# A change to a kernel

A Trainium2 kernel in Tile for eight cores. Each change is traced through the code before it is run; then its result is given, and at the end why.

## The inputs

From the reference program:

~~~python
D_MODEL = 1024
BATCH = 1
SEQ = 1024
DEPTH = 1
CONV_CH = D_MODEL
CONV_WIDTH = 31
RET_HEADS = 4
RET_QK_DIM = 256
RET_V_DIM = 512
RET_QK = RET_HEADS * RET_QK_DIM
RET_V = RET_HEADS * RET_V_DIM
RET_CHUNK = 128
ROPE_BASE = 10000.0
NORM_EPS = 1e-6
LN_EPS = 1e-5
SPLIT_SIZES = (
    CONV_CH,
    CONV_CH,
    CONV_CH,
    RET_QK,
    RET_QK,
    RET_V,
    RET_V,
    D_MODEL,
    D_MODEL,
)
IN_COLS = int(sum(SPLIT_SIZES))
SPLIT_POINTS = tuple(int(s) for s in np.cumsum(SPLIT_SIZES)[:-1])
kernel_name = "hybrid_conformer_conv_retention_gated_block"
_first_inputs = setup_float32
_narrow_inputs = setup_float32
~~~

The reference program's inputs, by name, type and shape, before any split over the cores:

~~~text
x: bfloat16 [1, 1024, 1024]
norm_gain: bfloat16 [1, 1024]
w_in: bfloat16 [1, 1024, 11264]
conv_dw_w: bfloat16 [1, 31, 1024]
conv_dw_b: bfloat16 [1, 1024]
conv_ln_g: bfloat16 [1, 1024]
conv_ln_b: bfloat16 [1, 1024]
w_conv_proj: bfloat16 [1, 1024, 1024]
ret_gn_g: bfloat16 [1, 2048]
w_ret_proj: bfloat16 [1, 2048, 1024]
w_out: bfloat16 [1, 1024, 1024]
final_gain: bfloat16 [1024]
~~~

## The kernel

This version passes the check below.

~~~python
import numpy as np
import ml_dtypes
from concourse import bass, mybir
from concourse.kernels.custom_comms.operand import get_peer_info
from concourse.libnrt import ArmIdentity
F32 = mybir.dt.float32
BF16 = mybir.dt.bfloat16
ACT = mybir.ActivationFunctionType
ALU = mybir.AluOpType
P = 128
N_ARMS = 128
WARM = 26
O_VAL, O_GLU, O_AG, O_Q, O_K, O_V, O_R, O_GA, O_GB = (
    0, 1024, 2048, 3072, 4096, 5120, 7168, 9216, 10240)
def input_shard_spec():
    return {}
def _rope_tables():
    inv = 10000.0 ** (-np.arange(0, 256, 2, dtype=np.float64) / 256)
    t = np.zeros((8, P, 4, 512), np.float64)
    for r in range(8):
        half, head = r // 4, r % 4
        pos = half * 512 + np.arange(512, dtype=np.float64)
        ang = inv[:, None] * pos[None, :]
        lg = np.log1p(-np.exp2(-5.0 - head))
        up, dn = np.exp(lg * pos), np.exp(-lg * pos) / 16.0
        t[r, :, 0] = np.cos(ang) * up
        t[r, :, 1] = np.sin(ang) * up
        t[r, :, 2] = np.cos(ang) * dn
        t[r, :, 3] = np.sin(ang) * dn
    return t.astype(ml_dtypes.bfloat16)
def _const_bf():
    c = np.zeros((P, 128 + 128 + 32 + 8), np.float32)
    c[:, 0:128] = np.eye(128)
    c[:, 128:256] = (np.arange(128)[None, :] >= np.arange(128)[:, None])
    c[:, 256:288] = (np.arange(128)[:, None] % 32 == np.arange(32)[None, :])
    for tau in range(31):
        c[tau, 288 + tau // 4] = 0.5
    return c.astype(ml_dtypes.bfloat16)
def _const_f():
    c = np.zeros((P, 128 + 4 + 8 + 256), np.float32)
    c[:, 0:128] = np.eye(128)
    for tau in range(31):
        c[tau, 128 + tau % 4] = 1.0
    for r in range(8):
        c[:, 132 + r] = r // 4
    c[:, 268:396] = np.arange(128)[:, None] % 32 == np.arange(128)[None, :] % 32
    c[:, 140:268] = np.arange(128)[:, None] % 64 == np.arange(128)[None, :] % 64
    return c
def kernel(tc, ins, outs):
    nc = tc.nc
    x, w_in = ins["x"], ins["w_in"]
    out = outs[0]
    rope_d = nc.inline_tensor(_rope_tables(), name="ropetab")
    cbf_d = nc.inline_tensor(_const_bf(), name="cbf")
    cf_d = nc.inline_tensor(_const_f(), name="cfp")
    u_d = [nc.dram_tensor(f"u_scratch{b}", [P, 544], BF16) for b in range(2)]
    with tc.sbuf_pool(name="sb", bufs=1) as sb, tc.sbuf_pool(name="tmp", bufs=2) as tmp, \
            tc.psum_pool(name="ps", bufs=8) as psp, tc.manual_schedule():
        def T2(name, shape, dt=BF16):
            return sb.tile(shape, dt, name=name, tag="t2", bufs=15)
        def T4(name, shape, dt=BF16):
            return sb.tile(shape, dt, name=name, tag="t4", bufs=7)
        def psum(name="pp", dt=F32, n=512):
            return psp.tile([P, n], dt, name=name, tag="pp")
        cbf = sb.tile([P, 296], BF16, name="cbf")
        cf = sb.tile([P, 396], F32, name="cf")
        ng = sb.tile([8, P], BF16, name="ng")
        vec = sb.tile([18, P], BF16, name="vec")
        nc.scalar.dma_start(cbf[:], cbf_d[:, :])
        nc.scalar.dma_start(cf[:], cf_d[:, :])
        nc.gpsimd.dma_start(ng[:], ins["norm_gain"].rearrange("o (a b) -> (o a) b", a=8))
        sp_pid = nc.sync.partition_id()
        pool_pid = nc.gpsimd.partition_id()
        sp_half, sp_q = sp_pid // 4, sp_pid % 4
        pl_q = pool_pid % 4
        xt = [T2(f"x{t}", [P, 1024]) for t in range(4)]
        wk = T4("wk", [P, 8, 256])
        def xload(t):
            nc.sync.dma_start(xt[t][:], x[0, bass.ds(sp_half * 512 + t * 128, 128), :])
        xload(0)
        xload(1)
        for k0 in (0, 4):
            nc.sync.dma_start(wk[:, k0:k0 + 4, :],
                              w_in[0].rearrange("(k p) c -> p k c", p=P)[:, k0:k0 + 4, bass.ds(sp_q * 256 + O_K, 256)])
        xload(2)
        xload(3)
        xh = sb.tile([32, 1024], BF16, name="xh")
        xo = sb.tile([P, 1024], BF16, name="xo")
        cw = sb.tile([31, 256], BF16, name="cw")
        nc.gpsimd.dma_start(cw[:], ins["conv_dw_w"][0, :, bass.ds(pl_q * 256, 256)])
        cw7 = sb.tile([7, 256], BF16, name="cw7")
        nc.gpsimd.dma_start(cw7[:], ins["conv_dw_w"][0, 24:31, bass.ds(pl_q * 256, 256)])
        nc.gpsimd.dma_start(vec[0:8, :], ins["conv_ln_g"].rearrange("o (a b) -> (o a) b", a=8))
        nc.gpsimd.dma_start(vec[8:16, :], ins["conv_ln_b"].rearrange("o (a b) -> (o a) b", a=8))
        nc.gpsimd.dma_start(vec[16:18, :], ins["conv_dw_b"].rearrange("o (a b) -> (o a) b", b=128)[bass.ds(pl_q * 2, 2), :])
        gnb = sb.tile([P, 512], BF16, name="gnb")
        fg2 = sb.tile([P, 512], BF16, name="fg2")
        fg4 = sb.tile([P, 256], BF16, name="fg4")
        sp_last = [None]
        def after(second, first):
            tc.add_manual_dep(second.ins, first.ins.name,
                              mybir.DependencyInfo(mybir.DependencyClass.Sync, mybir.DependencyReason.DATA),
                              reason="keeps the queue free for the exchange")
        def w8(name):
            return sb.tile([P, 8, 512], BF16, name=name, tag="w8", bufs=9)
        def wload(off, cols, name):
            t = T4(name, [P, 8, 256]) if cols == 256 else w8(name)
            src = w_in[0].rearrange("(k p) c -> p k c", p=P)
            nc.sync.dma_start(t[:], src[:, :, bass.ds(sp_q * cols + off, cols)])
            return t
        def wblock(nm, src, j, k0=0):
            t = w8(f"{nm}{j}{k0}")
            sp_last[0] = nc.sync.dma_start(t[:], src.rearrange("(k p) c -> p k c", p=P)[:, k0:k0 + 8, j * 512:(j + 1) * 512])
            return t
        rope = T4("rope", [P, 4, 512])
        wv = w8("wv")
        for k0 in (0, 4):
            nc.sync.dma_start(wv[:, k0:k0 + 4, :],
                              w_in[0].rearrange("(k p) c -> p k c", p=P)[:, k0:k0 + 4, bass.ds(sp_q * 512 + O_V, 512)])
        nc.sync.dma_start(xh[:], x[0, bass.ds(sp_half * 480, 32), :])
        nc.sync.dma_start(rope[:], rope_d[bass.ds(sp_pid, 1), :, :, :].rearrange("o p a b -> (o p) a b"))
        wglu = wload(O_GLU, 256, "wglu")
        wval = wload(O_VAL, 256, "wval")
        wq = wload(O_Q, 256, "wq")
        for h in range(2):
            nc.sync.dma_start(xo[h * 64:(h + 1) * 64, :], x[0, bass.ds(sp_pid * 64 + 512 * h, 64), :])
        nc.sync.dma_start(gnb[:], ins["ret_gn_g"][0:1, bass.ds(sp_q * 512, 512)].to_broadcast([P, 512]))
        wag = [[wblock("wag", w_in[0][:, O_AG:O_AG + 1024], j)] for j in range(2)]
        wr = wload(O_R, 512, "wr")
        wga = [[wblock("wga", w_in[0][:, O_GA:O_GA + 1024], 0)], [w8("wga10")]]
        ident = cbf[:, 0:128]
        cmask = cbf[:, 128:256]
        dmask = cbf[:, 256:288]
        bsel = cbf[0:31, 288:296]
        identf = cf[:, 0:128]
        ones1 = sb.tile([P, P], BF16, name="ones1")
        nc.vector.memset(ones1[:], 1.0)
        half_m = sb.tile([P, 8], F32, name="halfm")
        nc.vector.memset(half_m[:, 0:8], -0.5)
        ones_col = sb.tile([P, 1], BF16, name="ones_col")
        nc.vector.memset(ones_col[:], 1.0 / 1024)
        ones_bf = sb.tile([P, P], BF16, name="ones_bf")
        nc.vector.memset(ones_bf[:], 1.0 / 1024)
        ones_f = sb.tile([P, P], F32, name="ones_f")
        nc.vector.memset(ones_f[:], 1.0)
        eps_t = sb.tile([P, 1], F32, name="eps_t")
        nc.vector.memset(eps_t[:], 1e-6)
        ident2 = sb.tile([P, P], BF16, name="ident2")
        nc.vector.tensor_add(ident2[:], ident, ident)
        warm = sb.tile([P, 1], F32, name="warm")
        nc.scalar.activation(warm[:], half_m[:, 0:1], ACT.Silu)
        r_recv = sb.tile([P, 2, 512], BF16, name="r_recv")
        nc.vector.memset(r_recv[:], 0.0)
        u_recv = sb.tile([P, 8, 128], BF16, name="u_recv")
        o_recv = sb.tile([P, 8, 256], BF16, name="o_recv")
        f_recv = sb.tile([P, 8, 512], BF16, name="f_recv")
        f_rest = sb.tile([P, 4, 1024], BF16, name="f_rest")
        with tc.collective(replica_groups=[list(range(8))], sems=12,
                           shared_outs=[r_recv[:], u_recv[:], o_recv[:], f_recv[:], f_rest[:]]) as cc:
            s_r, s_u, s_o = cc.sems[0:3]
            s_f0, s_f, s_loc = (cc.sems[3], cc.sems[11]), cc.sems[4:8], cc.sems[8:11]
            def rsqrt(dst, src, eps):
                t = tmp.tile([P, 1], F32, name="rs_t")
                n = src.shape[0]
                nc.gpsimd.tensor_scalar(t[0:n], src, eps, None, op0=ALU.add)
                nc.gpsimd.tensor_tensor(dst, t[0:n], half_m[0:n, 0:1], op=ALU.pow)
            ngc = sb.tile([P, 8], F32, name="ngc")
            vps = psum("vps", BF16, 1024)
            pst = [[psum("tp") for _ in range(2)] for _ in range(2)]
            for _ in range(WARM):
                nc.tensor.matmul(pst[0][0][:, 0:128], ones1[:], ones1[:], start=True, stop=True)
            nc.tensor.transpose(vps[:, 0:8], ng[:], cbf[0:8, 0:8])
            nc.vector.tensor_copy(ngc[:], vps[:, 0:8])
            hT = sb.tile([P, 8, 544], BF16, name="hT")
            hTo = sb.tile([P, 8, 128], BF16, name="hTo")
            ss = sb.tile([P, 16], F32, name="ss")
            rst = sb.tile([P, 8], F32, name="rst")
            diags = []
            jA = T2("jA", [P, 1024])
            jD = T2("jD", [P, 1024])
            def stat_v(src, col, rows=P):
                nc.vector.scalar_tensor_tensor(jD[0:rows, 0:512], src[:, 512:1024], 1.0 / 1024, src[:, 512:1024],
                                               op0=ALU.mult, op1=ALU.mult, accum_out=ss[0:rows, 2 * col + 1:2 * col + 2])
            def stat_s(src, col, rows=P):
                nc.scalar.activation(jA[0:rows, 0:512], src[:, 0:512], ACT.Square, scale=1.0 / 32,
                                     accum_out=ss[0:rows, 2 * col:2 * col + 1])
                t = tmp.tile([P, 1], F32, name="rs_s")
                nc.gpsimd.tensor_scalar(t[0:rows], ss[0:rows, 2 * col:2 * col + 1], ss[0:rows, 2 * col + 1:2 * col + 2], 1e-6,
                                        op0=ALU.add, op1=ALU.add)
                nc.gpsimd.tensor_tensor(rst[0:rows, col:col + 1], t[0:rows], half_m[0:rows, 0:1], op=ALU.pow)
            def stat(src, col, rows=P):
                stat_v(src, col, rows)
                stat_s(src, col, rows)
            def diag(col, rows=P):
                d = sb.tile([P, P], BF16, name=f"diag{col}")
                nc.vector.tensor_scalar(d[0:rows, 0:rows], cbf[0:rows, 0:rows], rst[0:rows, col:col + 1], None, op0=ALU.mult)
                return d
            def x_T(t, tp):
                for hb in range(2):
                    for k4 in range(4):
                        nc.tensor.matmul(tp[hb][:, k4 * 128:(k4 + 1) * 128], xt[t][:, (hb * 4 + k4) * 128:(hb * 4 + k4 + 1) * 128],
                                         ident, start=True, stop=True)
                c = slice(32 + t * 128, 160 + t * 128)
                nc.vector.tensor_tensor(hT[:, 0:4, c], tp[0][:].rearrange("p (k s) -> p k s", k=4),
                                        ngc[:, 0:4].unsqueeze(2).to_broadcast([P, 4, 128]), op=ALU.mult)
                for kt in range(4, 8):
                    nc.scalar.activation(hT[:, kt, c], tp[1][:, (kt - 4) * 128:(kt - 3) * 128], ACT.Copy, scale=ngc[:, kt:kt + 1])
            def k_mm(t, kts):
                c0, n = t * 128, 128
                for kt in kts:
                    for b in range(2):
                        nc.tensor.matmul(kp[b][:, c0:c0 + n], wk[:, kt, b * 128:(b + 1) * 128],
                                         hT[:, kt, 32 + c0:32 + c0 + n], start=kt == 0 and t == 0, stop=kt == 7, skip_group_check=True)
            lo, hi = range(4), range(4, 8)
            x_T(0, pst[0])
            x_T(1, pst[1])
            kp = [psum("proj") for _ in range(2)]
            for kts in (lo, hi):
                for t in (0, 1):
                    k_mm(t, kts)
            stat(xt[0][:], 0)
            stat_v(xt[1][:], 1)
            x_T(2, [psum("tp") for _ in range(2)])
            x_T(3, [psum("tp") for _ in range(2)])
            for t in (2, 3):
                k_mm(t, range(8))
            stat_s(xt[1][:], 1)
            for t in (2, 3):
                stat(xt[t][:], t)
            kraw = T2("raw", [P, 2, 512])
            for b in range(2):
                nc.scalar.copy(kraw[:, b, :], kp[b][:])
            stat(xh[:], 4, 32)
            pidcol = sb.tile([32, 1], F32, name="pidcol")
            nc.gpsimd.tensor_copy(pidcol[:], cf[0:32, bass.ds(pool_pid + 132, 1)])
            nc.gpsimd.tensor_tensor(rst[0:32, 4:5], rst[0:32, 4:5], pidcol[:], op=ALU.mult)
            amat = sb.tile([31, 8, 4, 32], BF16, name="amat")
            for j in range(4):
                nc.gpsimd.tensor_scalar(amat[:, :, j, :], cw[:].rearrange("p (g c) -> p g c", g=8), cf[0:31, 128 + j:129 + j],
                                        None, op0=ALU.mult)
            def proj_T(w, dst):
                for b in range(2):
                    ps = psum("proj")
                    for kt in range(8):
                        nc.tensor.matmul(ps[:], w[:, kt, b * 128:(b + 1) * 128], hT[:, kt, 32:544],
                                         start=kt == 0, stop=kt == 7)
                    nc.scalar.copy(dst[:, b, :], ps[:])
            def rope_apply(raw, ci, dst):
                a = T2("rope_a", [P, 2, 512])
                b = T2("rope_b", [P, 2, 512])
                nc.vector.tensor_mul(a[:], raw[:], rope[:, ci:ci + 1, :].to_broadcast([P, 2, 512]))
                nc.vector.tensor_mul(b[:], raw[:], rope[:, ci + 1:ci + 2, :].to_broadcast([P, 2, 512]))
                nc.vector.tensor_sub(dst[:, 0, :], a[:, 0, :], b[:, 1, :])
                nc.vector.tensor_add(dst[:, 1, :], a[:, 1, :], b[:, 0, :])
            kT = T2("kT", [P, 2, 512])
            v = T4("v", [P, 4, 512], BF16)
            ks = sb.tile([P, 4, 256], BF16, name="ks")
            snap = [T2(f"snap{t}", [P, 2, 512]) for t in range(4)]
            def v_mm(t, ps, kts):
                for kt in kts:
                    nc.tensor.matmul(ps[:], hT[:, kt, 32 + t * 128:32 + (t + 1) * 128], wv[:, kt, :],
                                     start=kt == 0, stop=kt == 7)
            def vproj(t, ps=None):
                if ps is None:
                    ps = psum("vps")
                    v_mm(t, ps, range(8))
                else:
                    v_mm(t, ps, range(4, 8))
                nc.scalar.activation(v[:, t, :], ps[:], ACT.Copy, scale=rst[:, t:t + 1])
            def by_half(widths):
                for arm in tc.SwitchCoreId([mybir.EngineType.PE], n=N_ARMS):
                    yield widths[arm.logical % 8 // 4]
            def state(t):
                def mm(w):
                    for b in range(2):
                        nc.tensor.matmul(ups[b][:, 0:w], ks[:, t, b * 128:(b + 1) * 128], v[:, t, 0:w], start=t == 0, stop=True,
                                         skip_group_check=True)
                if t == 3:
                    for w in by_half((512, 1)):
                        mm(w)
                else:
                    mm(512)
                for b in range(2):
                    if b == 0:
                        nc.scalar.copy(snap[t][:, b, :], ups[b][:])
                    else:
                        nc.vector.tensor_copy(snap[t][:, b, :], ups[b][:])
            vp = [psum("vps") for _ in range(2)]
            for t in range(2):
                v_mm(t, vp[t], range(4))
            vproj(0, vp[0])
            rps = psum("rowf")
            for t in range(4):
                d = diag(t)
                nc.tensor.matmul(rps[:, t * 128:(t + 1) * 128], ones1[:], d[:], start=True, stop=True)
            rbc = sb.tile([P, 544], BF16, name="rbc")
            nc.vector.tensor_copy(rbc[:, 32:544], rps[:])
            nc.vector.tensor_tensor(rope[:, 2:4, :], rope[:, 2:4, :], rbc[:, 32:544].unsqueeze(1).to_broadcast([P, 2, 512]), op=ALU.mult)
            vps = psum("vps", BF16, 1024)
            nc.tensor.transpose(vps[:, 0:18], vec[:], cbf[0:18, 0:18])
            vcol = sb.tile([P, 18], F32, name="vcol")
            for b in range(2):
                nc.tensor.transpose(vps[:, 32 + 8 * b:39 + 8 * b], cw7[:, b * 128:(b + 1) * 128], cbf[0:7, 0:7])
            nc.vector.tensor_copy(vcol[:], vps[:, 0:18])
            wt7 = sb.tile([P, 16], F32, name="wt7")
            nc.vector.tensor_scalar(wt7[:], vps[:, 32:48], 0.5, None, op0=ALU.mult)
            vproj(1, vp[1])
            rope_apply(kraw, 2, kT)
            dh = diag(4, 32)
            hps = psum("hps")
            for kt in range(8):
                nc.tensor.matmul(hps[:, kt * 32:(kt + 1) * 32], xh[:, kt * 128:(kt + 1) * 128], ident[0:32, 0:32],
                                 start=True, stop=True)
            vproj(2)
            stat(xo[:], 5)
            do = diag(5)
            kps = psum("kps", BF16, 1024)
            for t in range(4):
                for b in range(2):
                    nc.tensor.transpose(kps[:, t * 256 + b * 128:t * 256 + (b + 1) * 128], kT[:, b, t * 128:(t + 1) * 128], ident)
            nc.vector.tensor_copy(ks[:].rearrange("p t d -> p (t d)"), kps[:])
            wps = psum("wps")
            for g in range(8):
                nc.tensor.matmul(wps[:, g * 8:(g + 1) * 8], amat[:, g, :, :].rearrange("p j c -> p (j c)"), bsel, start=True, stop=True)
            wcol = sb.tile([P, 64], BF16, name="wcol")
            nc.vector.tensor_copy(wcol[:], wps[:, 0:64])
            nc.tensor.matmul(hps[:, 256:288], ones1[0:32, :], dh[0:32, 0:32], start=True, stop=True)
            nc.vector.tensor_copy(rbc[:, 0:32], hps[:, 256:288])
            nc.vector.tensor_tensor(hT[:, :, 0:32], hps[:, 0:256].rearrange("p (k s) -> p k s", k=8),
                                    ngc[:, 0:8].unsqueeze(2).to_broadcast([P, 8, 32]), op=ALU.mult)
            w4 = T4("w4", [P, 8, 6, 32], BF16)
            for g in range(8):
                nc.gpsimd.tensor_tensor(w4[:, g], wcol[:, g * 8:g * 8 + 6].unsqueeze(2).to_broadcast([P, 6, 32]),
                                        dmask.unsqueeze(1).to_broadcast([P, 6, 32]), op=ALU.mult)
            G = T4("G", [P, 4, 512], BF16)
            acc = T4("acc", [P, 2, 512], F32)
            ups = [psp.tile([P, 512], F32, name=f"ups{i}", tag="pp") for i in range(2)]
            vproj(3)
            u4 = [sb.tile([P, 4, 540], BF16, name=f"u4{b}") for b in range(2)]
            for b in range(2):
                nc.vector.memset(u4[b][96:128, :, 539:540], 0.0)
            wgb0 = w8("wgb0")
            us = []
            for b in range(2):
                u = tmp.tile([P, 544], BF16, name="u")
                us.append(u)
                pg = [psum("pg") for _ in range(2)]
                pv = [psum("pv") for _ in range(2)]
                for w, pp in ((wglu, pg), (wval, pv)):
                    for i in (1, 0):
                        for kt in range(8):
                            nc.tensor.matmul(pp[i][:, 0:272], w[:, kt, b * 128:(b + 1) * 128], hT[:, kt, i * 272:(i + 1) * 272],
                                             start=kt == 0, stop=kt == 7)
                        if b == 0 and w is wglu and i == 1:
                            state(0)
                    if (b, w) != (1, wval):
                        state(1 if b == 0 and w is wglu else 2 if b == 0 else 3)
                rows = [rbc[:, i * 272:(i + 1) * 272] for i in range(2)]
                gs, th = [], []
                for i in range(2):
                    gs.append(tmp.tile([P, 272], F32, name="gs"))
                    nc.vector.tensor_mul(gs[i][:], pg[i][:, 0:272], rows[i])
                    th.append(tmp.tile([P, 272], BF16, name="th"))
                    nc.scalar.activation(th[i][:], gs[i][:], ACT.Tanh, scale=0.5)
                for i in range(2):
                    nc.vector.scalar_tensor_tensor(gs[i][:], th[i][:], 1.0, pv[i][:, 0:272], op0=ALU.add, op1=ALU.mult)
                    nc.vector.tensor_mul(u[:, i * 272:(i + 1) * 272], gs[i][:], rows[i])
                nc.sync.dma_start(u_d[b][:, :], u[:])
                nc.sync.dma_start(wgb0[:, 4 * b:4 * b + 4, :],
                                  w_in[0].rearrange("(k p) c -> p k c", p=P)[:, 4 * b:4 * b + 4, O_GB:O_GB + 512])
                for j in range(4):
                    n = 540 if j < 3 else 539
                    nc.sync.dma_start(u4[b][32 * j:32 * j + 32, :, 0:n],
                                      u_d[b][:, :].rearrange("(g c) s -> c g s", c=32)[:, :, j + 2:j + 2 + n])
            def tap(b, j):
                if j == 0:
                    nc.scalar.activation(acc[:, b], us[b][:, 26:538], ACT.Identity, scale=wt7[:, 8 * b:8 * b + 1], bias=vcol[:, 16 + b:17 + b])
                else:
                    nc.vector.scalar_tensor_tensor(acc[:, b], us[b][:, 26 + j:538 + j], wt7[:, 8 * b + j:8 * b + j + 1], acc[:, b],
                                                   op0=ALU.mult, op1=ALU.add)
            tap(0, 0)
            nc.sync.dma_start(wga[1][0][:], w_in[0].rearrange("(k p) c -> p k c", p=P)[:, :, O_GA + 512:O_GA + 1024])
            wgb = [[wgb0], [wblock("wgb", w_in[0][:, O_GB:O_GB + 1024], 1)]]
            wcp = [[w8("wcp0")]]
            for hb in range(2):
                ops_ = psum("ops")
                for k4 in range(4):
                    kt = hb * 4 + k4
                    nc.tensor.matmul(ops_[:, k4 * 128:(k4 + 1) * 128], xo[:, kt * 128:(kt + 1) * 128], do[:], start=True, stop=True)
                nc.vector.tensor_tensor(hTo[:, hb * 4:hb * 4 + 4, :], ops_[:].rearrange("p (k s) -> p k s", k=4),
                                        ngc[:, hb * 4:hb * 4 + 4].unsqueeze(2).to_broadcast([P, 4, 128]), op=ALU.mult)
            qraw = T2("raw", [P, 2, 512])
            proj_T(wq, qraw)
            qT = T2("qT", [P, 2, 512])
            nc.vector.tensor_tensor(rope[:, 0:2, :], rope[:, 0:2, :], rbc[:, 32:544].unsqueeze(1).to_broadcast([P, 2, 512]), op=ALU.mult)
            tap(0, 1)
            tap(0, 2)
            rope_apply(qraw, 0, qT)
            tap(1, 0)
            for j in range(1, 5):
                tap(1, j)
                tap(0, j + 2)
            for j in (5, 6):
                tap(1, j)
            def proj_own(ws, rhs, kts, mid=None):
                for hb in range(2):
                    ps = psum("own")
                    for b4 in range(4):
                        if mid and (hb, b4) == (0, 2):
                            mid()
                        for kt in range(kts):
                            nc.tensor.matmul(ps[:, b4 * 128:(b4 + 1) * 128], ws[hb][kt // 8][:, kt % 8, b4 * 128:(b4 + 1) * 128], rhs(kt),
                                             start=kt == 0, stop=kt == kts - 1)
                    yield ps
            def gate(ws, func, scale, g, mid=None):
                for hb, ps in enumerate(proj_own(ws, lambda kt: hTo[:, kt, :], 8, mid)):
                    nc.scalar.activation(g[:, hb * 4:hb * 4 + 4, :], ps[:].rearrange("p (k s) -> p k s", k=4), func, scale=scale)
                    yield
            u_send = T2("u_send", [P, 8, 128])
            sag = T2("sag", [P, 8, 128])
            for _ in gate(wag, ACT.Silu, 1.0, sag):
                pass
            for arm in tc.SwitchCoreId([mybir.EngineType.Pool], n=N_ARMS):
                r = arm.logical % 8
                base = arm.logical - r
                if r < 4:
                    dst = ArmIdentity_of(base + r + 4)
                    peer = get_peer_info(arm.pa, dst)
                    cc.remote_dma(r_recv[:], snap[3][:], remote_sem=s_r, pid=peer.peer_pid,
                                  routing_id=peer.peer_routing_id, dma_engine_mask=peer.peer_dma_mask)
                else:
                    src = ArmIdentity_of(base + r - 4)
                    peer = get_peer_info(src, arm.pa)
                    cc.wait_inc(s_r, bin(peer.peer_dma_mask).count("1"), acquire=[r_recv[:]])
            for b in range(2):
                ps = psum("cps")
                for t4 in range(6):
                    for gg in range(4):
                        g = 4 * b + gg
                        nc.tensor.matmul(ps[32 * gg:32 * gg + 32, :], w4[:, g, t4, :], u4[b][:, gg, 4 * t4:4 * t4 + 512],
                                         start=t4 == 0, stop=t4 == 5, tile_position=(0, 32 * gg), skip_group_check=True)
                u_evac = nc.vector.tensor_tensor(u_send[:].rearrange("p r (b s) -> p r b s", b=2)[:, :, b, :],
                                                 ps[:].rearrange("p (r s) -> p r s", r=8),
                                                 acc[:, b].rearrange("p (r s) -> p r s", r=8), op=ALU.add)
            inc_u = cc.remote_dma_broadcast_einops(u_recv[:], u_send[:], remote_sem=s_u, rearrange="R P S F -> S P R F")
            for k0 in (0, 4):
                sp_last[0] = nc.sync.dma_start(wcp[0][0][:, k0:k0 + 4, :], ins["w_conv_proj"][0].rearrange("(k p) c -> p k c", p=P)[:, k0:k0 + 4, 0:512])
            for t in range(3):
                nc.vector.tensor_add(snap[t][:], snap[t][:], r_recv[:])
            after(sp_last[0], u_evac)
            wcp.append([wblock("wcp", ins["w_conv_proj"][0], 1)])
            wrp = [[wblock("wrp", ins["w_ret_proj"][0], j, k0) for k0 in (0, 8)] for j in range(2)]
            wou = [[w8("wou0")]]
            def wou_half(j, k0):
                sp_last[0] = nc.sync.dma_start(wou[j][0][:, k0:k0 + 4, :], ins["w_out"][0].rearrange("(k p) c -> p k c", p=P)
                                               [:, k0:k0 + 4, j * 512:(j + 1) * 512])
            wou_half(0, 0)
            cc.wait_inc(s_u, inc_u, acquire=[u_recv[:]])
            scm = sb.tile([P, 4, P], BF16, name="scm")
            for t in range(4):
                ps = psum("rps")
                for kt in range(8):
                    nc.tensor.matmul(ps[:], hT[:, kt, 32 + t * 128:32 + (t + 1) * 128], wr[:, kt, :],
                                     start=kt == 0, stop=kt == 7)
                    if t == 2 and kt == 1:
                        uv = u_recv[:].rearrange("p (h q) (b s) -> p (q b) h s", h=2, b=2)
                        mps = psum("mps")
                        for cb in range(8):
                            nc.tensor.matmul(mps[:, 0:128].rearrange("p (h s) -> p h s", h=2), ones_bf[:], uv[:, cb], start=cb == 0, stop=cb == 7)
                        mean = sb.tile([P, 128], F32, name="mean")
                        nc.scalar.copy(mean[:], mps[:, 0:128])
                        dT = T2("dT", [P, 8, 128])
                        nc.vector.tensor_tensor(dT[:].rearrange("p k (h s) -> p k h s", h=2), uv,
                                                mean[:].rearrange("p (h s) -> p h s", h=2).unsqueeze(1).to_broadcast([P, 8, 2, 64]), op=ALU.subtract)
                        sq = T2("sq", [P, 8, 128])
                        nc.vector.tensor_mul(sq[:], dT[:], dT[:])
                    if t == 3 and kt == 2:
                        vps2 = psum("vps2")
                        for cb in range(8):
                            nc.tensor.matmul(vps2[:, 0:1], sq[:, cb, :], ones_col[:], start=cb == 0, stop=cb == 7)
                        vsb = sb.tile([P, 1], F32, name="vsb")
                        nc.vector.tensor_copy(vsb[:], vps2[:, 0:1])
                        lr = sb.tile([P, 1], F32, name="lr")
                        rsqrt(lr[:], vsb[:], 1e-5)
                        ldiag = sb.tile([P, P], F32, name="ldiag")
                        nc.vector.tensor_scalar(ldiag[:], identf, lr[:], None, op0=ALU.mult)
                sg = tmp.tile([P, 512], BF16, name="sg")
                nc.scalar.activation(sg[:], ps[:], ACT.Silu, scale=rst[:, t:t + 1])
                nc.vector.tensor_mul(G[:, t, :], sg[:], gnb[:])
                if t == 0:
                    sc = psum("sc")
                    for c in range(4):
                        for b in range(2):
                            nc.tensor.matmul(sc[:, c * 128:(c + 1) * 128], kT[:, b, c * 128:(c + 1) * 128],
                                             qT[:, b, c * 128:(c + 1) * 128], start=b == 0, stop=b == 1)
                    nc.vector.tensor_tensor(scm[:], sc[:].rearrange("p (c s) -> p c s", c=4),
                                            cmask.unsqueeze(1).to_broadcast([P, 4, P]), op=ALU.mult)
            ga = T2("ga", [P, 8, 128])
            uf = T2("uf", [P, 8, 128])
            def ln_end():
                rps2 = psum("rps2")
                nc.tensor.matmul(rps2[:, 0:128], ones_f[:], ldiag[:], start=True, stop=True)
                lrb = sb.tile([P, 128], BF16, name="lrb")
                nc.scalar.copy(lrb[:], rps2[:, 0:128])
                z = T2("z", [P, 8, 128])
                nc.vector.tensor_tensor(z[:], dT[:], lrb[:].unsqueeze(1).to_broadcast([P, 8, 128]), op=ALU.mult)
                for cb in range(8):
                    (nc.vector if cb < 5 else nc.gpsimd).tensor_scalar(z[:, cb, :], z[:, cb, :], vcol[:, cb:1 + cb], vcol[:, 8 + cb:9 + cb],
                                            op0=ALU.mult, op1=ALU.add)
                nc.scalar.activation(uf[:], z[:], ACT.Silu)
            ga_it = gate(wga, ACT.Tanh, 0.5, ga, ln_end)
            next(ga_it)
            next(ga_it)
            o_send = T4("o_send", [P, 8, 256], BF16)
            st8 = sb.tile([P, 4, 2], F32, name="st8")
            rr = sb.tile([P, 4], F32, name="rr")
            rdiag = sb.tile([P, 4, P], BF16, name="rdiag")
            ogs = []
            pos = []
            for c in range(4):
                po = psum("po")
                S = r_recv if c == 0 else snap[c - 1]
                def cross(w):
                    for b in range(2):
                        nc.tensor.matmul(po[:, 0:w], qT[:, b, c * 128:(c + 1) * 128], S[:, b, 0:w], start=b == 0, stop=False,
                                         skip_group_check=True)
                if c == 0:
                    for w in by_half((1, 512)):
                        cross(w)
                else:
                    cross(512)
                nc.tensor.matmul(po[:], scm[:, c, :], v[:, c, :], start=False, stop=True, skip_group_check=True)
                pos.append(po)
            def ret_stat(c):
                bst = tmp.tile([P, 6], F32, name="bst")
                nc.vector.bn_stats(bst[:], pos[c][:])
                nc.vector.bn_aggr(st8[:, c, :], bst[:])
                rsqrt(rr[:, c:c + 1], st8[:, c, 1:2], 1e-5)
            def ret_norm(c):
                og = tmp.tile([P, 512], BF16, name=f"og{c}", bufs=1)
                nc.vector.scalar_tensor_tensor(og[:], pos[c][:], st8[:, c, 0:1], G[:, c, :], op0=ALU.subtract, op1=ALU.mult)
                nc.vector.tensor_scalar(rdiag[:, c, :], ident, rr[:, c:c + 1], None, op0=ALU.mult)
                ogs.append(og)
            for c in (0, 1):
                ret_stat(c)
            for c in range(4):
                ret_norm(c)
                if c < 2:
                    ret_stat(c + 2)
            nc.vector.tensor_mul(uf[:], uf[:], sag[:])
            def ret_out(c):
                pt = psum("pt")
                for e in range(4):
                    nc.tensor.matmul(pt[:, e * 128:(e + 1) * 128], ogs[c][:, e * 128:(e + 1) * 128], rdiag[:, c, :], start=True, stop=True)
                return (nc.scalar.copy if c < 3 else nc.vector.tensor_copy)(
                    o_send[:].rearrange("p r (e s) -> p r e s", e=4)[:, 2 * c:2 * c + 2, :, :],
                    pt[:].rearrange("p (e r s) -> p r e s", e=4, r=2))
            gb = T2("gb", [P, 8, 128])
            gb_it = gate(wgb, ACT.Tanh, 0.5, gb)
            next(gb_it)
            ret_out(0)
            ret_out(1)
            next(gb_it)
            ret_out(2)
            o_evac = ret_out(3)
            inc_o = cc.remote_dma_broadcast_einops(o_recv[:], o_send[:], remote_sem=s_o, rearrange="R P S F -> S P R F")
            wou.append([w8("wou1")])
            wou_half(1, 0)
            after(sp_last[0], o_evac)
            wou_half(0, 4)
            wou_half(1, 4)
            for j in range(4):
                nc.sync.dma_start(fg4[32 * j:32 * j + 32, :],
                                  ins["final_gain"].rearrange("(o d) -> o d", o=1)[:, j * 256:(j + 1) * 256].to_broadcast([32, 256]))
            for j in range(2):
                nc.sync.dma_start(fg2[64 * j:64 * j + 64, :],
                                  ins["final_gain"].rearrange("(o d) -> o d", o=1)[:, j * 512:(j + 1) * 512].to_broadcast([64, 512]))
            cc.wait_inc(s_o, inc_o, acquire=[o_recv[:]])
            ov = o_recv[:].rearrange("p (h q) (e s) -> p (q e) h s", h=2, e=4)
            m = T2("m", [P, 8, 128])
            t1 = T2("t1", [P, 8, 128])
            for hb, ps in enumerate(proj_own(wcp, lambda kt: uf[:, kt, :], 8)):
                nc.vector.scalar_tensor_tensor(t1[:, hb * 4:hb * 4 + 4, :], ga[:, hb * 4:hb * 4 + 4, :], 1.0,
                                               ps[:].rearrange("p (k s) -> p k s", k=4), op0=ALU.add, op1=ALU.mult)
            jk = T2("jk", [P, 1024])
            def yb_mm(ps, h, hb, blocks):
                for b4 in blocks:
                    for kt in range(16):
                        nc.tensor.matmul(ps[:, b4 * 64:(b4 + 1) * 64], wrp[hb][kt // 8][:, kt % 8, b4 * 128:(b4 + 1) * 128],
                                         ov[:, kt, h, :], start=kt == 0, stop=kt == 15)
            def yb_gate(ps, h, hb, lo=0, hi=4):
                rows = (slice(None), slice(hb * 4 + lo, hb * 4 + hi), slice(h * 64, (h + 1) * 64))
                t2 = tmp.tile([P, 4, 64], BF16, name="t2")
                nc.vector.scalar_tensor_tensor(t2[:, lo:hi], gb[rows], 1.0,
                                               ps[:, lo * 64:hi * 64].rearrange("p (k s) -> p k s", k=hi - lo),
                                               op0=ALU.add, op1=ALU.mult)
                nc.vector.tensor_add(m[rows], t1[rows], t2[:, lo:hi])
            def yb(h, hb):
                ps = psum("yb")
                yb_mm(ps, h, hb, range(4))
                yb_gate(ps, h, hb)
            pieces = ((0, 64, 2), (64, 32, 4), (96, 32, 4))
            def out_mm(i, ps, cbs):
                r0, n, nj = pieces[i]
                w = 1024 // nj
                for cb in cbs:
                    for j in range(nj):
                        if cb < 0:
                            lhsT, rhs = ident2[:, r0:r0 + n], xo[:, j * w:(j + 1) * w]
                        else:
                            c0 = j * w
                            lhsT, rhs = m[:, cb, r0:r0 + n], wou[c0 // 512][0][:, cb, c0 % 512:c0 % 512 + w]
                        nc.tensor.matmul(ps[n * j:n * j + n, 0:w], lhsT, rhs, start=cb < 0, stop=cb == 7,
                                         tile_position=(0, n * j), skip_group_check=True)
            rgs, frs = {}, {}
            def sumsq(i, ps, mid=None):
                w = 1024 // pieces[i][2]
                sq1 = sb.tile([P, 1], F32, name=f"sq1{i}")
                rg = rgs[i] = T2(f"rg{i}", [P, 512], BF16 if i else F32)
                nc.scalar.activation(jk[:, 0:w], ps[:, 0:w], ACT.Square, scale=0.5 / 32, accum_out=sq1[:])
                pp = psum("pair")
                nc.tensor.matmul(pp[:, 0:1], cf[:, 140:268] if i == 0 else cf[:, 268:396], sq1[:], start=True, stop=True)
                nc.vector.scalar_tensor_tensor(rg[:, 0:w], ps[:, 0:w], 0.5, (fg2 if i == 0 else fg4)[:], op0=ALU.mult, op1=ALU.mult)
                if mid:
                    mid()
                fr = frs[i] = sb.tile([P, 1], F32, name=f"fr{i}")
                nc.scalar.activation(fr[:], pp[:, 0:1], ACT.Abs_reciprocal_sqrt, bias=eps_t[:])
            fs = {}
            def finish(i):
                if i == 0:
                    mine = f_recv[:, 0, :]
                    nc.scalar.activation(mine, rgs[i][:, 0:512], ACT.Copy, scale=frs[i][:])
                else:
                    fs[i] = T2(f"fs{i}", [P, 256])
                    mine = fs[i][:]
                    nc.vector.tensor_scalar(mine, rgs[i][:, 0:256], frs[i][:], None, op0=ALU.mult)
                for arm in tc.SwitchCoreId([mybir.EngineType.Pool], n=N_ARMS):
                    r = arm.logical % 8
                    if r:
                        peer = get_peer_info(arm.pa, ArmIdentity_of(arm.logical - r))
                        if i == 0:
                            parts, sem = [(f_recv[:, r, :], mine)], s_f0[r // 4]
                        else:
                            p0 = 64 * (i - 1) + 32 * (r // 4)
                            parts = [(f_rest[p0:p0 + 32, r % 4, j * 256:(j + 1) * 256], fs[i][32 * j:32 * j + 32, :]) for j in range(4)]
                            sem = s_f[2 * (i - 1) + r // 4]
                        for dst, src in parts:
                            cc.remote_dma(dst, src, remote_sem=sem, pid=peer.peer_pid, routing_id=peer.peer_routing_id,
                                          dma_engine_mask=peer.peer_dma_mask, local_sem=s_loc[i])
                        if i == 2:
                            n = bin(peer.peer_dma_mask).count("1")
                            for k, src in enumerate((f_recv[:, 0, :], fs[1][:], fs[2][:])):
                                cc.wait_inc(s_loc[k], 4 * n if k else n, acquire_for_writing=[src])
            def own_slot(i, engs):
                for j, eng in enumerate(engs):
                    o = f_rest[64 * (i - 1):64 * (i - 1) + 32, 0, j * 256:(j + 1) * 256]
                    (eng.copy if eng is nc.scalar else eng.tensor_copy)(o, fs[i][32 * j:32 * j + 32, :])
            nc.scalar.activation(warm[:], eps_t[:], ACT.Abs_reciprocal_sqrt)
            yb(0, 0)
            yb(0, 1)
            fps = [psum("fps")]
            out_mm(0, fps[0], range(-1, 8))
            ps = psum("yb")
            yb_mm(ps, 1, 0, (0, 1))
            sumsq(0, fps[0])
            yb_mm(ps, 1, 0, (2, 3))
            yb_gate(ps, 1, 0)
            finish(0)
            for lo in (0, 2):
                ps = psum("yb")
                yb_mm(ps, 1, 1, (lo, lo + 1))
                yb_gate(ps, 1, 1, lo, lo + 2)
            fps += [psum("fps") for _ in range(2)]
            out_mm(1, fps[1], range(-1, 8))
            out_mm(2, fps[2], range(-1, 4))
            sumsq(1, fps[1])
            out_mm(2, fps[2], range(4, 8))
            finish(1)
            sumsq(2, fps[2], lambda: own_slot(1, (nc.vector, nc.vector, nc.gpsimd, nc.scalar)))
            finish(2)
            own_slot(2, (nc.vector, nc.vector, nc.scalar, nc.scalar))
            for arm in tc.SwitchCoreId([mybir.EngineType.Pool, mybir.EngineType.SP, mybir.EngineType.Activation], n=N_ARMS):
                if arm.logical % 8 == 0:
                    def arrivals(ranks, each):
                        return each * sum(bin(get_peer_info(ArmIdentity_of(arm.logical + q), arm.pa).peer_dma_mask).count("1") for q in ranks)
                    cc.wait_inc(s_f0[0], arrivals(range(1, 4), 1), acquire=[f_recv[:, 1:4, :]])
                    cc.wait_inc(s_f0[1], arrivals(range(4, 8), 1), acquire=[f_recv[:, 4:8, :]])
                    for b in range(4):
                        near = b % 2 == 0
                        cc.wait_inc(s_f[b], arrivals(range(1, 4) if near else range(4, 8), 4),
                                    acquire=[f_rest[32 * b:32 * b + 32, 1 if near else 0:4, :]])
                    for g in range(2):
                        for j in range(2):
                            rows = out[0].rearrange("(h g r s) (j d) -> h g j s r d", h=2, g=2, r=4, j=2)[0, g, j]
                            nc.sync.dma_start(rows, f_recv[64 * j:64 * j + 64, 4 * g:4 * g + 4, :])
                    for b in range(4):
                        rows = out[0].rearrange("(h g r i s) d -> h g i s r d", h=2, g=2, r=4, i=2)[1, b % 2, b // 2]
                        (nc.scalar if b % 2 else nc.sync).dma_start(rows, f_rest[32 * b:32 * b + 32, :, :])
def ArmIdentity_of(logical):
    for k in range(N_ARMS):
        a = _ARMS[k]
        if a.logical == logical:
            return a.pa
    raise AssertionError(logical)
_ARMS = [ArmIdentity(k, n=N_ARMS) for k in range(N_ARMS)]
~~~

## The check

Each version is built for the chip and then run in the instruction-level simulator with its race detector on. The run must end, and the outputs must be finite and agree with the reference within bounds. A version can fail by a data race, a semaphore race, a deadlock, NaN or inf, wrong values, a read of memory that it has not written, or a refusal by the build. The simulator fills memory that was never written with NaN and refuses most reads of bytes that still belong to an earlier tile. Tile gives a tile its slot at its first write; tiles of one tag take their slots in the order in which the code first writes them, while other ready work may be reordered; a deadlock over slots is found when the kernel is built.

## Change 1, to the kernel above

~~~diff
--- before.py
+++ after.py
@@ -88,8 +88,8 @@
         xo = sb.tile([P, 1024], BF16, name="xo")
         cw = sb.tile([31, 256], BF16, name="cw")
         nc.gpsimd.dma_start(cw[:], ins["conv_dw_w"][0, :, bass.ds(pl_q * 256, 256)])
-        cw7 = sb.tile([7, 256], BF16, name="cw7")
-        nc.gpsimd.dma_start(cw7[:], ins["conv_dw_w"][0, 24:31, bass.ds(pl_q * 256, 256)])
+        cw11 = sb.tile([11, 256], BF16, name="cw11")
+        nc.gpsimd.dma_start(cw11[:], ins["conv_dw_w"][0, 20:31, bass.ds(pl_q * 256, 256)])
         nc.gpsimd.dma_start(vec[0:8, :], ins["conv_ln_g"].rearrange("o (a b) -> (o a) b", a=8))
         nc.gpsimd.dma_start(vec[8:16, :], ins["conv_ln_b"].rearrange("o (a b) -> (o a) b", a=8))
         nc.gpsimd.dma_start(vec[16:18, :], ins["conv_dw_b"].rearrange("o (a b) -> (o a) b", b=128)[bass.ds(pl_q * 2, 2), :])
@@ -300,10 +300,10 @@
             nc.tensor.transpose(vps[:, 0:18], vec[:], cbf[0:18, 0:18])
             vcol = sb.tile([P, 18], F32, name="vcol")
             for b in range(2):
-                nc.tensor.transpose(vps[:, 32 + 8 * b:39 + 8 * b], cw7[:, b * 128:(b + 1) * 128], cbf[0:7, 0:7])
+                nc.tensor.transpose(vps[:, 32 + 16 * b:43 + 16 * b], cw11[:, b * 128:(b + 1) * 128], cbf[0:11, 0:11])
             nc.vector.tensor_copy(vcol[:], vps[:, 0:18])
-            wt7 = sb.tile([P, 16], F32, name="wt7")
-            nc.vector.tensor_scalar(wt7[:], vps[:, 32:48], 0.5, None, op0=ALU.mult)
+            wt11 = sb.tile([P, 32], F32, name="wt11")
+            nc.vector.tensor_scalar(wt11[:].rearrange("p (b j) -> p b j", b=2)[:, :, 0:11], vps[:, 32:64].rearrange("p (b j) -> p b j", b=2)[:, :, 0:11], 0.5, None, op0=ALU.mult)
             vproj(1, vp[1])
             rope_apply(kraw, 2, kT)
             dh = diag(4, 32)
@@ -372,13 +372,21 @@
                     n = 540 if j < 3 else 539
                     nc.sync.dma_start(u4[b][32 * j:32 * j + 32, :, 0:n],
                                       u_d[b][:, :].rearrange("(g c) s -> c g s", c=32)[:, :, j + 2:j + 2 + n])
-            def tap(b, j):
-                if j == 0:
-                    nc.scalar.activation(acc[:, b], us[b][:, 26:538], ACT.Identity, scale=wt7[:, 8 * b:8 * b + 1], bias=vcol[:, 16 + b:17 + b])
+            def tap(b, j, e=nc.vector):
+                w = wt11[:, 16 * b + j:16 * b + j + 1]
+                x = us[b][:, 22 + j:534 + j]
+                if e is nc.scalar:
+                    nc.scalar.activation(acc[:, b], x, ACT.Identity, scale=w, bias=vcol[:, 16 + b:17 + b])
+                elif e is nc.gpsimd:
+                    pr = G[:, 2 * (j % 2):2 * (j % 2) + 2, :].rearrange("p t d -> p (t d)").bitcast(F32)
+                    nc.scalar.activation(pr, x, ACT.Copy, scale=w)
+                    nc.gpsimd.tensor_add(acc[:, b], acc[:, b], pr)
                 else:
-                    nc.vector.scalar_tensor_tensor(acc[:, b], us[b][:, 26 + j:538 + j], wt7[:, 8 * b + j:8 * b + j + 1], acc[:, b],
-                                                   op0=ALU.mult, op1=ALU.add)
-            tap(0, 0)
+                    e.scalar_tensor_tensor(acc[:, b], x, w, acc[:, b], op0=ALU.mult, op1=ALU.add)
+            tap(0, 0, nc.scalar)
+            for j in range(1, 5):
+                tap(0, j, nc.gpsimd)
+            tap(1, 4, nc.scalar)
             nc.sync.dma_start(wga[1][0][:], w_in[0].rearrange("(k p) c -> p k c", p=P)[:, :, O_GA + 512:O_GA + 1024])
             wgb = [[wgb0], [wblock("wgb", w_in[0][:, O_GB:O_GB + 1024], 1)]]
             wcp = [[w8("wcp0")]]
@@ -393,15 +401,14 @@
             proj_T(wq, qraw)
             qT = T2("qT", [P, 2, 512])
             nc.vector.tensor_tensor(rope[:, 0:2, :], rope[:, 0:2, :], rbc[:, 32:544].unsqueeze(1).to_broadcast([P, 2, 512]), op=ALU.mult)
-            tap(0, 1)
-            tap(0, 2)
+            tap(1, 5)
+            tap(1, 6)
             rope_apply(qraw, 0, qT)
-            tap(1, 0)
-            for j in range(1, 5):
+            tap(0, 5)
+            for j in range(7, 11):
                 tap(1, j)
-                tap(0, j + 2)
-            for j in (5, 6):
-                tap(1, j)
+                tap(0, j - 1)
+            tap(0, 10)
             def proj_own(ws, rhs, kts, mid=None):
                 for hb in range(2):
                     ps = psum("own")
@@ -434,11 +441,11 @@
                     cc.wait_inc(s_r, bin(peer.peer_dma_mask).count("1"), acquire=[r_recv[:]])
             for b in range(2):
                 ps = psum("cps")
-                for t4 in range(6):
+                for t4 in range(5 + b):
                     for gg in range(4):
                         g = 4 * b + gg
                         nc.tensor.matmul(ps[32 * gg:32 * gg + 32, :], w4[:, g, t4, :], u4[b][:, gg, 4 * t4:4 * t4 + 512],
-                                         start=t4 == 0, stop=t4 == 5, tile_position=(0, 32 * gg), skip_group_check=True)
+                                         start=t4 == 0, stop=t4 == 4 + b, tile_position=(0, 32 * gg), skip_group_check=True)
                 u_evac = nc.vector.tensor_tensor(u_send[:].rearrange("p r (b s) -> p r b s", b=2)[:, :, b, :],
                                                  ps[:].rearrange("p (r s) -> p r s", r=8),
                                                  acc[:, b].rearrange("p (r s) -> p r s", r=8), op=ALU.add)
@@ -474,7 +481,7 @@
                                                 mean[:].rearrange("p (h s) -> p h s", h=2).unsqueeze(1).to_broadcast([P, 8, 2, 64]), op=ALU.subtract)
                         sq = T2("sq", [P, 8, 128])
                         nc.vector.tensor_mul(sq[:], dT[:], dT[:])
-                    if t == 3 and kt == 2:
+                    if t == 3 and kt == 4:
                         vps2 = psum("vps2")
                         for cb in range(8):
                             nc.tensor.matmul(vps2[:, 0:1], sq[:, cb, :], ones_col[:], start=cb == 0, stop=cb == 7)
~~~

### Trace

1. Hunks in order.
- Hunk 1: `cw7` [7,256] becomes `cw11` [11,256], loaded from rows 20:31.
- Hunk 2: transposes go to `vps` columns 32:43 and 48:59. `wt7` [P,16] becomes `wt11` [P,32], written in columns 0:11 of each 16.
- Hunk 3: `tap` takes an engine, reads `us` from column 22+j, and stages products in a float32 view of `G` (tag t4). Six taps are issued earlier.
- Hunk 4: the remaining taps are reordered around `rope_apply(qraw, 0, qT)`.
- Hunk 5: the PE convolution runs `range(5 + b)` with stop at `4 + b`.
- Hunk 6: the variance matmuls move from kt 2 to kt 4 of t = 3.

2. Hunk 1. `conv_dw_w` has 31 rows, so 20:31 is eleven rows and lies inside it. `cw11[:]` is filled whole by that one load. Bytes per partition stay at 512, and `wt11` grows by 64 bytes over `wt7`, so space hardly moves. A search of the printed diff for `cw7` and `wt7` leaves no reader of either.

3. Hunk 2: are the transposes legal, and is anything unwritten read? For b = 0 the output is [128,11] at columns 32..42. For b = 1 it is at columns 48..58. The input is [11,128] and the identity `cbf[0:11, 0:11]`, so the shapes agree. The tile is BF16 like the input. The Trainium skill states that a transpose of 2-byte elements writes slots in pairs as 4-byte words and that an odd last slot is paired with zero. The starts are bytes 64 and 96, both word aligned, so elements 0..10 land at their own addresses and only columns 43 and 59 receive the zero. Neither column is in 0:18, 32:43 or 48:59, so nothing useful is hit.

4. The reader takes `vps[:, 32:64]` as (b, j) with 16 columns per b and keeps 0:11, which is columns 32..42 and 48..58: exactly the written ones. The output keeps the same columns of `wt11`. Tap reads use column `16 * b + j` with j at most 10, at most 26, and 26 = 16 + 10 was written. The gaps 11..15 and 27..31 stay unwritten and unread.

5. Hunk 3, indices. Tap tau reads `u` at s + tau + 2: `u4` is loaded with shift `j + 2` and read from `4 * t4`. With tau = 20 + j the start is 22 + j, as coded. At j = 0 the slice is 22:534, at j = 5 it is 27:539, at j = 10 it is 32:544. The tile is 544 wide, so the last slice ends on its edge.

6. Is every tap counted once? For b = 0, PE covers t4 = 0..4, tau 0..19. The taps are j = 0 (ACT), 1..4 (through Pool), 5, then 6..9 from `tap(0, j - 1)` with j = 7..10, then 10. That gives tau 20..30. For b = 1, PE covers t4 = 0..5, tau 0..23. The taps are 4 (ACT), 5, 6, then 7..10, giving tau 24..30. Each list is whole with no repeat. The factor 0.5 is in `bsel` for PE and in the `wt11` scaling for the taps. The bias enters once per b, by the ACT tap that first writes `acc[:, b]`.

7. Who writes `acc[:, b]` before it is read? `tap(0, 0, nc.scalar)` writes half 0 before the Pool adds. `tap(1, 4, nc.scalar)` writes half 1 before `tap(1, 5)`. Both `us[0]` and `us[1]` were filled in the b loop above; tag u has two slots and two tiles.

8. The view of `G`. The tile is [P,4,512] BF16, 4096 bytes. Two rows give 1024 bf16, which are 512 float32, matching `acc[:, b]`. j odd uses rows 2:4 (byte 2048), j even rows 0:2 (byte 0), both float32 aligned. ACT `Copy` with a [P,1] float32 scale from `wt11` is legal as an ACTIVATE scale operand. The Pool add has only SBUF operands, all float32, so the ban on PSUM for that engine is not touched.

9. Can the ping-pong race? j = 1 is written by ACT, then read by Pool. j = 3 rewrites the same rows and must follow the Pool add of j = 1. These are tile accesses of one tile, so the tracked write-after-read dependency puts a semaphore there. The running sum on `acc[:, 0]` passes ACT, Pool four times, then DVE in `tap(0, 5)`; each is a tracked dependency. The Pool adds touch the same partitions from one to the next, so each Q7 core reads only its own 16.

10. Can this wait chain cycle? ACT order is tap(0,0), product 1, product 2, product 3 (after add 1), product 4 (after add 2), tap(1,4). Pool add 1 needs tap(0,0) and product 1, both earlier on ACT. Pool work in front, such as the `w4` multiplies, needs `wcol`, which comes from PE and DVE work earlier in the code. Every wait points backward in code.

11. Slots of t4: seven. First writes are wk, rope, wglu, wval, wq, v, w4, then acc, G, o_send. Is G too early now? Its first write moves from the `sg` loop to product 1. At that point rope and wq are still live, with v, w4 and acc. wk was last read by `k_mm`, so acc has a free slot. wglu and wval were last read in the b = 1 trip of the loop above, so two slots are free for G. If slots were handed out in strict rotation, G would get rope's, whose last reader `rope_apply(qraw, 0, qT)` depends on ACT copies queued behind product 1, a cycle. The allocator takes from a pool of free slots, so a free wglu or wval slot serves and that cycle does not arise. o_send, tenth, comes much later, after further releases.

12. The later use of `G`: `nc.vector.tensor_mul(G[:, t, :], sg[:], gnb[:])` overwrites all four rows, t = 0..3. It follows on DVE after `tap(0, 5)`, which already waited for Pool add 4, so no staged product is read afterwards or overwritten early.

13. Hunk 4. DVE now runs taps 5 and 6 of half 1 before the rope; they need `acc[:, 1]` from ACT. `tap(0, 5)` needs Pool. Both producers precede them in the code. All SBUF inputs start at partition 0, so no quadrant mismatch appears.

14. Hunk 5. For b = 0 the first group matmul has start at t4 = 0 and stop at t4 = 4; for b = 1 stop is at 5. `u4` reads reach 4*5 + 512 = 532 columns at most, inside 540. `wcol` still supplies six columns per g; the sixth is unused for b = 0.

15. Hunk 6. `sq` is written in the t = 2 trip. `ldiag` is first read in `ln_end`, after the loop. The order of first writes among psum tiles keeps `vps2` after the t = 3 `rps`.

16. Weighing. No data, index or ordering fault was found. The riskiest access is the early first write to `G` through the float32 view; its slot is covered by wglu and wval having finished in the loop above, and its reuse by the tracked dependencies. What remains uncertain is the slot policy, which would show as a deadlock. The forecast is that the version passes.

Verdict before the run: it passes the check (chance of passing: 84 in 100).

### Result

The version passed the check.

## Why change 1 passed

A near version read memory that it had not written, or went out of bounds:

~~~text
concourse.bass_interp.WorkerFailure: Worker process crashed during simulation: 1 (exit code 1), 2 (exit code 1), 3 (exit code 1), 4 (exit code 1), 5 (exit code 1), 6 (exit code 1), 7 (exit code 1), 8 (exit code 1)
Worker 1 raised RuntimeError: Attempt to read data for psum tensor vps_424 (id: 15) accessed memory that's potentially conflicting with
- tp_295 (line 64, id: 9)
(The other workers' errors are in this exception's `raised`, and on stderr.)
~~~

From that version to this one:

~~~diff
--- before.py
+++ after.py
@@ -304,5 +304,5 @@
             nc.vector.tensor_copy(vcol[:], vps[:, 0:18])
             wt11 = sb.tile([P, 32], F32, name="wt11")
-            nc.vector.tensor_scalar(wt11[:], vps[:, 32:64], 0.5, None, op0=ALU.mult)
+            nc.vector.tensor_scalar(wt11[:].rearrange("p (b j) -> p b j", b=2)[:, :, 0:11], vps[:, 32:64].rearrange("p (b j) -> p b j", b=2)[:, :, 0:11], 0.5, None, op0=ALU.mult)
             vproj(1, vp[1])
             rope_apply(kraw, 2, kT)
~~~

The easiest place to break is the read of `vps`. The transposes write `vps[:, 32 + 16 * b:43 + 16 * b]`, that is columns 32..42 and 48..58. By the Trainium skill an odd count of 2-byte elements is paired with a zero, so columns 43 and 59 are written too. Columns 44..47 and 60..63 get nothing from this tile.

The near version read `vps[:, 32:64]` whole. Its message says that a read of `vps_424` touched memory potentially conflicting with `tp_295`, an earlier PSUM tile. The message prints no columns, but the refused bytes must lie among the ten that the repair no longer reads, 43..47 and 59..63, and eight of those are the ones this tile never writes. The only differing line is the `tensor_scalar` that fills `wt11`. The present form reads `[:, :, 0:11]` of each 16, exactly the columns the transposes name. The rule that decides is the check's: most reads of bytes still belonging to an earlier tile are refused, and this `tensor_scalar` read was.

The kernel before the change read `vps[:, 32:48]` after writes to 32:39 and 40:47. Its only gaps, columns 39 and 47, are the slots that the pairing fills, which likely protected it.

The skipped columns of `wt11` are harmless: `tap` reads columns 0..10 and 20..26 only, so none of 11..15 or 27..31.

On a chip. No chip run of this version is shown, and a pass in the simulator leaves that open.

The trace in hindsight. Steps 3 and 4 decided it: they list the written columns and find the reader's columns "exactly the written ones", which is the line the near version lacked.

Step 1 is false in "Six taps are issued earlier". Six tap calls stand where one stood; four (half 0, tau 20..23) are new, tau 24 of half 0 was already at that place, and only tau 24 of half 1 moved up from after `rope_apply(qraw, 0, qT)`.

Step 14 is loose in "the sixth is unused for b = 0": the `w4` multiply still reads all six `wcol` columns for every g, and only the sixth plane of `w4` goes unread for g = 0..3.

Step 16 called the early write to `G` the riskiest access; the near run points to the `vps` read instead. Step 11 rested on the allocator taking any free slot; the result settles that no slot deadlock arises here, and that no race was reported on `G` or `acc`.

To carry over. When short transposes are spread to a wider stride in a PSUM tile, compare the columns they write, including the zero that pairs an odd last 2-byte slot, with every column the evacuating instruction reads; a gap may still belong to an earlier tile.
